# A change to a kernel

A Trainium2 kernel in Tile. Each change is traced through the code before it is run; then its result is given, and at the end why.

## The inputs

From the reference program:

~~~python
D_MODEL = 1024
BATCH = 1
SEQ = 512
DEPTH = 2
HEAD_DIM = 64
MIX_WIDTH = D_MODEL
A_HEADS = 4
DIFF_QK_DIM = HEAD_DIM // 2
DIFF_V_DIM = HEAD_DIM
B_HEADS = 6
C_HEADS = 6
DILATED_PATTERNS = ((128, 1), (512, 4), (2048, 16))
Q_BLOCK = 128
ROPE_THETA = 10000.0
D_FF = 2816
CONV_WIDTH = 3
NORM_EPS = 1e-6
SUBLN_EPS = 1e-5
FORGET_BIAS_INIT = 4.0
A_Q = A_HEADS * 2 * DIFF_QK_DIM
A_K = A_HEADS * 2 * DIFF_QK_DIM
A_V = A_HEADS * DIFF_V_DIM
B_W = B_HEADS * HEAD_DIM
C_W = C_HEADS * HEAD_DIM
IN_COLS = A_Q + A_K + A_V + 3 * B_W + 3 * C_W + C_HEADS
DEPTH_2 = 1
CHUNK = 64
N_MEM = 256
D_MIX = D_MODEL
D_RNN = D_MIX // 2
D_ATT = D_MIX - D_RNN
N_RNN_BLOCKS = 8
RNN_BLOCK = D_RNN // N_RNN_BLOCKS
CONV_WIDTH_2 = 4
RG_LRU_C = 8.0
N_ATT_HEADS = 8
ATT_HEAD_DIM = D_ATT // N_ATT_HEADS
LEFT_CHUNKS = 8
BAND = (LEFT_CHUNKS + 1) * CHUNK
REL_CLIP = 128
N_XHEADS = 4
XHEAD_DIM = D_MODEL // N_XHEADS
N_GROUPS = 4
EXPERTS_PER_GROUP = 8
N_EXPERTS = N_GROUPS * EXPERTS_PER_GROUP
def setup_inputs(seed=0):
    out = dict(first_inputs(seed))
    for name, value in second_inputs(seed + 1).items():
        if name != "x":
            out[name + "_2"] = value
    return out
def setup_inputs(seed=0):
    import zlib
    import numpy as np
    out = dict(_drawn_inputs(seed))
    spreads = {}
    factors = {'g_attn': 3.802,
     'subln_g': 3.404,
     'g_mlp': 3.593,
     'conv_b': 3.867,
     'rnn_ba_2': 8.0,
     'rnn_bx_2': 4.858,
     'gn_att_w_2': 3.18,
     'ln2_w_2': 8.0,
     'mem_norm_w_2': 8.0,
     'router_group_b_2': 64.0,
     'router_expert_b_2': 38.352,
     'final_norm_w_2': 7.772,
     'ln3_w_2': 8.0}
    for name, (base, spread) in spreads.items():
        noise = np.random.default_rng([zlib.crc32(name.encode()), seed]).standard_normal(out[name].shape)
        drawn = base * np.exp(spread * noise) if base else spread * noise
        out[name] = jnp.asarray(drawn.astype(out[name].dtype))
    for name, factor in factors.items():
        out[name] = (out[name] * factor).astype(out[name].dtype)
    return out
~~~

## The kernel

This version passes the check below. Parts that the changes do not touch are left out, as marked.

~~~python
import math
from contextlib import ExitStack, contextmanager, nullcontext
import numpy as np
import concourse.bass as bass
import concourse.tile as tile
from concourse import mybir
F32 = mybir.dt.float32
F32R = mybir.dt.float32r
I32 = mybir.dt.int32
AF = mybir.ActivationFunctionType
ALU = mybir.AluOpType
PSUM = bass.MemoryType.PSUM
P = 128
T = 512
D = 1024
KD = D // P
NT = T // P
DFF = 2816
KF = DFF // P
HF = KF // 2
# ... lines 21 to 35 left out
    at = [((j + 0.5) / len(l) + 0.2 * (n > 0), n, f) for n, l in enumerate(lists) for j, f in enumerate(l)]
# ... lines 37 to 62 left out
    def __init__(self, B, nk, dim, scale=None, n=T, pool=None):
        self.B, self.nk, self.dim, self.scale, self.n, self.r = B, nk, dim, scale, n, None
# ... lines 65 to 74 left out
        B = self.B
        n = (s.stop - s.start) // P
        ps = B.pst("sum")[:, :n]
# ... lines 78 to 89 left out
class Block:
    def __init__(self, tc, I, ctx):
        self.tc, self.nc, self.I = tc, tc.nc, I
# ... lines 93 to 95 left out
        self.ps = ctx.enter_context(tc.tile_pool(name="ps", bufs=1, space=PSUM))
# ... lines 97 to 100 left out
        self.wp = self.dense2.enter_context(self.pool("wp"))
# ... lines 102 to 127 left out
        raw = self.wp.tile([P, WCH], F32, tag="wr", name="wr", bufs=3)[:, :n]
        pool, nb = (self.wx, 3) if x else (self.wp, 3)
        hi = pool.tile([P, WCH], F32R, tag="wh", name="wh", bufs=nb)[:, :n]
# ... lines 131 to 144 left out
        mm(ps, wh, ah, start=first, stop=False)
        mm(ps, wh, al, start=False, stop=False)
        mm(ps, wl, ah, start=False, stop=last)
# ... lines 148 to 150 left out
        return self.ps.tile([P, T], F32, tag=tag, name=name, bufs=BANKS[tag])
# ... lines 152 to 163 left out
    def fm(self, ps, w, act, s=slice(0, T), ks=None):
# ... lines 165 to 168 left out
        ps = self.acc()
# ... lines 170 to 179 left out
    def residual(self, srcs, act, kt_n, gate, norms, tail=0, pre=lambda: None, after=None, begun=()):
        nc = self.nc
        def done(n, ps, s):
# ... lines 183 to 189 left out
            if after is not None:
                after(n)
        n0 = len(srcs) - tail
        for n, (ps, w) in enumerate(begun):
# ... lines 194 to 227 left out
        return [self.wchunk(src[kp], 4 * n, x) for kp in range(KD // 4)]
    def tt(self, name, n=T):
        return self.tmp.tile([P, T], F32, tag="t", name=name, bufs=5)[:, :n]
    def lnexp(self):
        self.nc.scalar.preload_act_table_set("natural_log_exp_and_others")
    def rsqrt(self, sums, dim, w, eps=None):
        nc = self.nc
        epst, epsv = (self.epsn, 1e-6) if eps is None else eps
        t = self.vec.tile([P, 4, w], F32, name="rs", tag=f"rs{w}", bufs=4)
        v, y, a, r = (t[:, i] for i in range(4))
        nc.scalar.activation(y, sums, AF.Ln, bias=epst, scale=1.0 / dim)
        nc.vector.tensor_scalar(v, sums, 1.0 / dim, epsv, op0=ALU.mult, op1=ALU.add)
        nc.scalar.activation(y, y, AF.Exp, scale=-0.5)
        nc.vector.scalar_tensor_tensor(a, y, -0.5, y, op0=ALU.mult, op1=ALU.mult)
        nc.vector.tensor_mul(a, a, v)
        nc.vector.scalar_tensor_tensor(r, a, 1.5, y, op0=ALU.add, op1=ALU.mult)
        return r
    def spread(self, r, name="R"):
        R = self.pst(name)
        for j in range(r.shape[1]):
            self.nc.tensor.transpose(R[:, j * P:(j + 1) * P], r[:, j:j + 1].to_broadcast([P, P]), self.ident)
        return R[:, :r.shape[1] * P]
    def hslot(self, k, n=T):
        return (self.hp.tile([P, T], F32R, tag=f"hh{k}", name="hh")[:, :n],
                self.hp.tile([P, T], F32R, tag=f"hl{k}", name="hl")[:, :n])
    def apply(self, k, x, s, R, gain, shift=None, slot=None, keep=None):
        nc = self.nc
        hh, hl = slot
        t = self.tt("hn", s.stop - s.start)
        nc.vector.scalar_tensor_tensor(t, x[:, s], gain[:, k:k + 1], R, op0=ALU.mult, op1=ALU.mult)
        if shift is None:
            nc.scalar.copy(hh[:, s], t)
            nc.vector.tensor_sub(hl[:, s], t, hh[:, s])
        else:
            nc.scalar.activation(hh[:, s], t, AF.Identity, bias=shift[:, k:k + 1])
            nc.vector.scalar_tensor_tensor(hl[:, s], t, shift[:, k:k + 1], hh[:, s], op0=ALU.add, op1=ALU.subtract)
        if keep is not None:
            keep(k, t, s)
    def gsplit(self, src, g, slot):
        nc = self.nc
        nc.scalar.activation(slot[0], src, AF.Identity, scale=g)
        nc.vector.scalar_tensor_tensor(slot[1], src, g, slot[0], op0=ALU.mult, op1=ALU.subtract)
    def spread_to(self, r, t):
        self.nc.scalar.copy(t, self.spread(r))
        return t
    def normed(self, norm, gain, shift=None, keep=None, ahead=AHEAD):
        slots = [self.hslot(k) for k in range(KD)]
        def act_of(hf):
            with self.tc.high_priority(offset=ahead):
                R = self.spread(norm.rstd(hf))
                for k in range(KD):
                    self.apply(k, self.x[k], HALF[hf], R, gain, shift, slots[k], keep)
            return slots
        return slots, act_of
    def mod_begin(self, layer):
        nc = self.nc
        mod = self.vec.tile([P, 48], F32, name="mod", tag="mod", bufs=2)
        bm = self.vec.tile([P, 48], F32, name="bm", tag="bm", bufs=2)
        nc.sync.dma_start(out=bm, in_=self.I["b_mod"][layer])
        return mod, bm
    def mod_part(self, layer, mod, bm, cols, pool=None):
        nc = self.nc
        for j in cols:
            if pool is None:
                w = self.wp.tile([P, WCH], F32, tag="wr", name="wm", bufs=3)[:, :D]
            else:
                w = pool.tile([P, D], F32, tag="wm", name="wm", bufs=4)
            nc.sync.dma_start(out=w, in_=self.I["w_mod"][layer, j])
            nc.vector.scalar_tensor_tensor(w, w, 1.0, self.scb, op0=ALU.mult, op1=ALU.mult, accum_out=mod[:, j:j + 1])
            nc.vector.tensor_add(mod[:, j:j + 1], mod[:, j:j + 1], bm[:, j:j + 1])
    def score(self, i, pairs, bias, st, m=0):
        nc = self.nc
        n = (i + 1) * P
        ps = self.bank("s", "s")[:, :n]
        q = slice(i * P, (i + 1) * P)
        for a, (qs, ks) in enumerate(pairs):
            nc.tensor.matmul(ps, qs[:, q], ks[:, :n], start=a == 0, stop=a == len(pairs) - 1)
        e = self.at.tile([P, n], F32, tag=f"e{i}", name="e", bufs=2)
        lo, den = st[:, m, 0, i:i + 1], st[:, m, 1, i:i + 1]
        nc.vector.tensor_tensor_reduce(out=e, in0=ps, in1=bias, scale=1.0, scalar=3e38,
# ... lines 308 to 314 stand in the diff
        def s(i, m):
            e = self.score(i, pairs[m], bias_of(i), st, m)
            two.append(e)
            if m < len(pairs) - 1:
                return
            nc.vector.reciprocal(st[:, :len(pairs), 1, i], st[:, :len(pairs), 1, i])
            p[i] = two[0]
            if lam is not None:
                nc.vector.tensor_mul(st[:, 1, 1, i:i + 1], st[:, 1, 1, i:i + 1], lam)
                nc.scalar.mul(e, e, st[:, 1, 1, i:i + 1])
                nc.vector.scalar_tensor_tensor(p[i], p[i], st[:, 0, 1, i:i + 1], e, op0=ALU.mult, op1=ALU.subtract)
            else:
                if i == NT - 1:
                    nc.scalar.mul(e, e, st[:, 0, 1, i:i + 1])
# ... lines 329 to 335 stand in the diff
        groups = [(0,), (1, 3), (2,)]
        at, hl, po = {}, {}, []
        def turn(g):
            pt, c = self.pst(), 0
            for j in g:
                at[j] = c
                for i in range(j, NT):
                    nc.tensor.transpose(pt[:, c:c + P], p[i][:, j * P:(j + 1) * P], self.ident)
                    c += P
            ph = self.at.tile([P, T], F32R, tag="ph", name="ph", bufs=2)[:, :c]
            pl = self.at.tile([P, T], F32R, tag="pl", name="pl", bufs=2)[:, :c]
            self.split(pt[:, :c], ph, pl)
            hl[g] = (ph, pl)
        def product(g):
            if not po:
                po.append(self.bank("pv", "pv"))
            for h in hl[g]:
                for j in g:
                    n = (NT - j) * P
                    nc.tensor.matmul(po[0][:, j * P:], v_of(j), h[:, at[j]:at[j] + n], start=j == 0 and h is hl[g][0],
                                     stop=h is hl[g][1] and j == groups[-1][-1])
        def end():
            product(groups[2])
            t = self.tt("ot")[:64]
            nc.scalar.copy(t, po[0][64:128, :])
            nc.vector.tensor_add(out, po[0][0:64, :], t)
            if after is not None:
                after()
        def mid(a):
            turn(groups[a])
            product(groups[a - 1])
        return [lambda: turn(groups[0]), lambda: mid(1), lambda: mid(2), end]
    def tm_pieces(self, groups, ntt=NT):
        mm = self.nc.tensor.matmul
        todo, slow = [], []
        ws = None
        for gi, (src, n, act, each, end, more) in enumerate(groups):
            ws = ws if ws is not None else self.wtm(src, n)
            nws = None
            for tt in range(ntt):
                s = slice(tt * P, (tt + 1) * P)
                ps = self.acc()[:, :n]
                for k in range(KD):
                    wh, wl = ws[k // 4]
                    ah, al = act[k]
                    w = slice(k % 4 * n, (k % 4 + 1) * n)
                    mm(ps, ah[:, s], wh[:, w], start=k == 0, stop=False)
                    mm(ps, ah[:, s], wl[:, w], start=False, stop=False)
                    mm(ps, al[:, s], wh[:, w], start=False, stop=k == KD - 1)
                    if k == KD - 1:
                        each(tt, ps)
                    if k % 2:
                        yield True
                    if k % 2 and (tt > 0 or k > 4):
                        l = todo if todo and k in (1, 5) else slow
                        if l:
                            yield l.pop(0)() or True
                if tt == 1 and gi + 1 < len(groups):
                    nws = [self.wchunk(groups[gi + 1][0][0], 4 * groups[gi + 1][1])]
            if nws is not None:
                with self.tc.high_priority(offset=AHEAD):
                    nws.append(self.wchunk(groups[gi + 1][0][1], 4 * groups[gi + 1][1]))
            ws = nws
            todo += end()
            slow += more()
        todo += slow
        while todo:
            yield todo.pop(0)() or True
    def operands(self, qk, kind, qscale, out, mark, second=None):
        nc = self.nc
        d = 32 if kind == "A" else 64
        n = P // d
        op = lambda: self.at.tile([P, T], F32R, tag="op", name="op", bufs=self.nop)
        S = []
        def turned(a):
            pt = self.pst()
            for tt in range(NT):
                nc.tensor.transpose(pt[:, tt * P:(tt + 1) * P], qk[tt][:, a * P:(a + 1) * P], self.ident)
            return pt
        def queries():
# ... lines 416 to 454 left out
    def qk_copy(self, ps, r=None):
# ... lines 456 to 462 left out
        for tt, ps in enumerate(pss):
# ... lines 464 to 469 left out
def first_block(B, debug=None):
# ... lines 471 to 473 left out
    nc, I = B.nc, B.I
# ... lines 475 to 503 left out
        for j, ps in enumerate(B.linear_tm(I["xv_w"][c], mn, ntt=2)):
# ... lines 505 to 508 left out
def first_block_(B, const, debug):
    tc, nc, I = B.tc, B.nc, B.I
    B.scb = const.tile([P, D], F32, name="scb")
    B.epss = const.tile([P, 1], F32, name="epss")
# ... lines 513 to 550 left out
    B.strip = B.cload("strip", [P, T], const)
    B.bbias = B.cload("bbias", [P, T], const)
    B.ropeA = B.cload("ropeA", [P, NT, 2, 32], const)
    B.ropeB = B.cload("ropeB", [P, NT, 2, 64], const)
    B.ltri = B.cload("ltri1", [P, P], const)
    B.oneblk = B.cload("oneblk", [P, 2], const)
    wb = pro
    for layer in range(2):
# ... lines 559 to 567 left out
        nc.sync.dma_start(out=lp.rearrange("p a b -> p (a b)"), in_=bcast(I["lam"][layer], 128))
# ... lines 569 to 576 left out
        lam = lv[:, 2:3]
# ... lines 578 to 587 left out
        with B.pool("op") as op:
            o = [op.tile([P, T], F32, name=f"o{k}") for k in range(KD)]
            with B.pool("at") as at:
                B.at, B.nop = at, 14
                begun, oh = attention(B, layer, h, first, o, lam, sg, fb, late, I["w_out"][layer])
# ... lines 593 to 616 left out
        with B.pool("mlp") as mp:
            z = {}
            for f in range(KF):
# ... lines 620 to 628 left out
                                               op0=ALU.mult, op1=ALU.add)
                if f > 0:
                    pu = B.linear_fm(up[f], h, KD)
                last = nc.scalar.activation(y, y, AF.Silu)
                nc.vector.tensor_mul(y, y, pu)
                zh = mp.tile([P, T], F32R, tag=f"zh{f % HF}", name="zh")
                zl = mp.tile([P, T], F32R, tag=f"zl{f % HF}", name="zl")
                B.split(y, zh, zl)
                z[f % HF] = (zh, zl)
                if layer == 0:
                    late(1)
                    if f % 2 == 1:
                        B.mod_part(1, *mods[1], range(f // 2 * 48 // 11, (f // 2 + 1) * 48 // 11))
                down = [I["w_down"][layer, f // HF, n] for n in range(KD)]
                if f == HF - 1:
                    for n in range(KD):
                        ps = B.linear_fm(down[n], z, HF)
                        nc.vector.scalar_tensor_tensor(B.x[n], ps, mod[:, 40 + n:41 + n], B.x[n],
                                                       op0=ALU.mult, op1=ALU.add)
                elif f == KF - 1:
                    with tc.issue_after(last.ins):
                        B.lnexp()
                    if layer == 0:
                        got = B.residual(down, z, HF, mod[:, 40:48], nms, 1, lambda: B.wtm(I["w_qkv"][1, 0], x=True))
                    else:
                        h2 = [B.hslot(k) for k in range(KD)]
                        B.residual(down, z, HF, mod[:, 40:48], nms, after=None if debug is not None else
                                   lambda n: B.gsplit(B.x[n], gg[:, n:n + 1], h2[n]))
        nm = nms[0]
        if debug is not None and layer == debug[1] and debug[0] == "x":
            for k in range(KD):
                nc.sync.dma_start(out=I["dbg"][k], in_=B.x[k])
            wb.close()
            return
    return nms, gf, h2, wb
def log1p_exp_neg(nc, a, e, u):
    nc.scalar.activation(e, a, AF.Exp, scale=-1.0)
    nc.vector.tensor_scalar(u, e, 1.0, None, op0=ALU.add)
    nc.scalar.activation(a, u, AF.Ln)
    nc.vector.tensor_scalar(u, u, -1.0, None, op0=ALU.add)
    nc.vector.tensor_sub(u, e, u)
    nc.scalar.activation(e, a, AF.Exp, scale=-1.0)
    nc.vector.tensor_mul(u, u, e)
    nc.vector.tensor_add(a, a, u)
def attention(B, layer, h, first, o, lam, sg, fb, late, w_out):
    tc, nc, I, at = B.tc, B.nc, B.I, B.at
    w = I["w_qkv"][layer]
    B.acc_set(False)
    strip_of = lambda i: B.strip[:, T - (i + 1) * P:]
    bbias_of = lambda i: B.bbias[:, T - (i + 1) * P:]
    V, qk, QK, st = {}, {}, {}, {}
    fz = at.tile([P, NT, 6], F32, tag="fz", name="fz", bufs=1)
    def decayed(f, S, M2, S2):
        nc.gpsimd.tensor_copy(S2[:64], S[:64])
        nc.gpsimd.tensor_copy(S2[64:66], B.ones[64:66, :1].to_broadcast([2, T]))
        nc.scalar.copy(M2[64:66], st["f"][f // 4][32 * (f % 4):32 * (f % 4) + 2])
        return S2[:66], M2[:66]
    def unit(u):
        qk[u], QK[u] = [], []
        def each(tt, ps):
            if u < 5:
                cs, d = (B.ropeA, 32) if u < 2 else (B.ropeB, 64)
                qk[u].append(B.rope(ps[:, :256], d, cs[:, tt]))
            else:
                qk[u].append(B.qk_copy(ps))
            if u == FU:
                nc.vector.tensor_add(fz[:, tt], ps[:, 256:], fb)
        def end():
            return B.operands(qk[u], "A" if u < 2 else "B", -(32 ** -0.5) if u < 2 else -0.125, QK[u], f"q{u}",
                              (lambda j, *a: decayed(2 * u - 10 + j, *a)) if u >= 5 else None)
        src = I["w_c0"][layer] if u == FU else w[u - (u > FU)]
        return src, 262 if u == FU else 256, h, each, end, (lambda: forget_rows(B, fz, st)) if u == FU else list
    def values(c):
        def each(tt, ps):
            if tt == 0:
                V[c] = [at.tile([P, 4, 2, 64], F32R, tag=f"v{j}", name="v", bufs=2) for j in range(NT)]
            B.v_split([ps], V[c][tt:])
        return w[7 + c], 256, h, each, lambda: [lambda: f"v{c}"], list
    def head(hd):
        u, s = hd // 2, hd % 2
# ... lines 709 to 716 stand in the diff
            oh.append(B.hslot(k))
            B.split(o[k], *oh[k])
        for k in range(6):
            ready(k)
        yield True
        for n in range(3):
            begun.append((B.acc() if n < 2 else B.bank("s", "s"), B.wtile(w_out[n], KD)))
            for k in range(6):
                B.fm(*begun[n], oh, ks=[k])
                yield True
            if n == 1:
                yield "o6"
                ready(6)
                for a in range(2):
                    B.fm(*begun[a], oh, ks=[6])
                    yield True
        B.fm(*begun[2], oh, ks=[6])
        yield True
    def pieces():
        yield from B.tm_pieces([unit(1), unit(2), values(1), unit(3), unit(4), values(2), unit(5), unit(6),
                                values(3), unit(7)])
        yield from ends()
    for tt, ps in enumerate(first):
        u0 = unit(0) if tt == 0 else u0
        u0[3](tt, ps)
    turns = u0[4]()
    v0 = values(0)
    for tt, ps in enumerate(B.linear_tm(v0[0], h)):
        v0[3](tt, ps)
        for f in turns[tt * len(turns) // NT:(tt + 1) * len(turns) // NT]:
            f()
    with tc.manual_schedule(engines={mybir.EngineType.PE}):
        fill = Filler(pieces(), 192)
        left, more = [], []
        for _ in range(LEAD):
            fill.step()
        for g in range(17):
            if g < 16:
                if g % 2 == 0 and g:
                    fill.upto(f"q{g // 2}")
                steps, rest = head(g)
            else:
                steps, rest = [], []
            if g % 4 == 1:
                fill.upto(f"v{g // 4}") if g > 1 else None
            mods = [lambda: late(1)] * MODS[g]
            fill.weave(interleave(steps, left, more, mods), sum(SHARE[:g + 1]) / sum(SHARE) if g < 14 else 1 + (g - 13) / 24)
            left = rest
            more = subln(B, o[g // 2 - 1], sg) if g in (2, 4) else []
        fill.rest()
    oh.append(B.hslot(7))
    B.split(o[7], *oh[7])
    return begun, oh
def subln(B, o, sg):
    nc = B.nc
    st = {}
    def sums():
        sq = B.tt("sq")
        nc.scalar.activation(sq, o, AF.Square)
        ps = B.pst("sum")[:, :2 * NT]
        for j in range(NT):
            nc.tensor.matmul(ps[:, 2 * j:2 * j + 2], sq[:, j * P:(j + 1) * P], B.oneblk, start=True, stop=True)
        r = B.rsqrt(ps, 64, 2 * NT, (B.epss, 1e-5))
        st["w"] = w = B.tt("rw")
        nc.vector.tensor_copy(w.rearrange("p (a d) -> p a d", d=64), r[:, :, None].to_broadcast([P, 2 * NT, 64]))
    def scale():
        w = st["w"]
        R = B.pst("R")
        for j in range(NT):
            nc.tensor.transpose(R[:, j * P:(j + 1) * P], w[:, j * P:(j + 1) * P], B.ident)
        nc.vector.scalar_tensor_tensor(o, o, sg, R, op0=ALU.mult, op1=ALU.mult)
    return [sums, scale]
def forget_rows(B, fz, st):
    nc, at = B.nc, B.at
    sm = lambda nm, dt=F32: at.tile([P, NT, 6], dt, tag=nm, name=nm, bufs=1)
    f2 = lambda t: t.rearrange("p a b -> p (a b)")
    hl, ts = [], {}
    out = st["f"] = []
    def logs():
        a, e, u = sm("fa"), sm("fe"), sm("fu")
# ... lines 797 to 804 left out
        ps = B.pst()[:, :NT * 6]
# ... lines 806 to 826 left out
def second_block_dense(B, first, h3, debug=None):
    tc, nc, I = B.tc, B.nc, B.I
# ... lines 829 to 831 left out
    with ExitStack() as xs:
# ... lines 833 to 856 left out
        for hd in range(4):
            es = []
            st = xa.tile([P, 2, NT], F32, tag="st", name="st", bufs=4)
            for i in range(NT):
                ps = B.bank("s", "s")[:, :256]
                s = slice(i * P, (i + 1) * P)
                for a in range(2):
                    k = 2 * hd + a
# ... lines 865 to 883 left out
            for n in range(2):
                ps = B.bank("pv", "pv")
                f = slice((2 * hd + n) * P, (2 * hd + n + 1) * P)
                for j in range(2):
                    B.mm3(ps, vm[j][0][:, f], vm[j][1][:, f], *pt2[j], j == 0, j == 1)
                oh.append(B.hslot(2 * hd + n))
# ... lines 890 to 892 left out
    B.residual([I["xo_w"][n] for n in range(KD)], oh, KD, None, [nm], after=h3())
    return nm
def mixer2(B, first):
    tc, nc, I = B.tc, B.nc, B.I
# ... lines 897 to 1015 left out
def chunk_attention(B, at, h, r12, gn, ya, nr, Rr, st):
    tc, nc, I = B.tc, B.nc, B.I
    w = I["w_qkv2"]
    V, qk, QK, Y = {}, {}, {}, {}
    def unit(u):
        qk[u], QK[u] = [], []
        return (w[u], 256, h, lambda tt, ps: qk[u].append(B.qk_copy(ps, r12[:, tt:tt + 1])),
                lambda: B.operands(qk[u], "B", -0.125, QK[u], f"q{u}"), list)
# ... lines 1024 to 1029 left out
    def head(hd):
        u, s = hd // 2, hd % 2
        if s == 0:
            Y[u] = at.tile([P, T], F32, tag="y", name="y", bufs=2)
        sb = at.tile([P, T], F32, tag="strip", name="strip", bufs=2)
        nc.sync.dma_start(out=sb, in_=I["rel"][hd])
        nc.vector.tensor_scalar(sb, sb, -1.0, None, op0=ALU.mult)
        nc.vector.memset(sb[0:64, T - 64:], BIG)
        def after():
            if u == 0:
                B.spread_to(nr.rstd(), Rr)
                st["na"] = Norm(B, 4, 512)
            st["na"].add(u, Y[u], slice(0, T))
            B.gsplit(Y[u], gn[:, 4 + u:5 + u], ya[u])
        return B.head([QK[u][s]], lambda i: sb[:, T - (i + 1) * P:],
                      lambda j: V[hd // 4][j][:, hd % 4], Y[u][s * 64:(s + 1) * 64], after=after if s else None)
    u0, v0 = unit(0), values(0)
    for tt, ps in enumerate(B.linear_tm(u0[0], h)):
        u0[3](tt, ps)
    turns = u0[4]()
    for tt, ps in enumerate(B.linear_tm(v0[0], h)):
# ... lines 1051 to 1053 left out
    with tc.manual_schedule(engines={mybir.EngineType.PE}):
        fill = Filler(B.tm_pieces([unit(1), unit(2), values(1), unit(3)]), 72)
        left = []
        for g in range(9):
            steps, rest = [], []
            if g < 8:
                if g % 2 == 0 and g:
                    fill.upto(f"q{g // 2}")
                steps, rest = head(g)
            if g == 5:
                fill.upto("v1")
            fill.weave(interleave(steps, left), (g + 1) / 6)
# ... lines 1066 to 1079 left out
        nc, I = B.nc, B.I
        self.B = B
        wr = mp.tile([P, KD, 36], F32, name="wrt")
        self.wh = mp.tile([P, KD, 36], F32R, name="wrh")
# ... lines 1084 to 1092 left out
        self.slot = mp.tile([P, 1], F32, name="slot")
# ... lines 1094 to 1119 left out
        B, nc, small, mp = self.B, self.B.nc, self.small, late
        self.late = late
        ps = self.ps
# ... lines 1123 to 1204 left out
class Experts:
    def __init__(self, B, er, hd, y2, nr, nh, nw=2):
        self.B, self.er0, self.er, self.hd, self.y2, self.nr, self.nh, self.nw = B, er, er, hd, y2, nr, nh, nw
# ... lines 1208 to 1212 left out
    def gather(self, i, ix):
        self.B.nc.gpsimd.indirect_dma_start(out=self.gx[i], out_offset=None, in_=self.hd[:, :],
# ... lines 1215 to 1219 left out
            return self.er0.tile([P, D], F32, tag="wr", name="ewr", bufs=self.nr)
        return self.er.tile([P, D], F32, tag="wr", name="ewr", bufs=self.nr1)
    def halves(self, raw):
        nc = self.B.nc
        hi = self.er.tile([P, D], F32R, tag="wh", name="ewh", bufs=self.nh)
# ... lines 1225 to 1233 left out
        self.B.nc.sync.dma_start(out=raw, in_=src)
        return self.halves(raw)
    def run(self, i, gu, dn, sidx, w, r, y=None, then=lambda: None):
        B, nc, wk = self.B, self.B.nc, self.wk
# ... lines 1238 to 1289 left out
def overflow(B, rt, ex, mp, hd, y2):
    tc, nc, I = B.tc, B.nc, B.I
# ... lines 1292 to 1296 left out
    with tc.If(rv > CAP):
        with tc.tile_pool(name="ov", bufs=1) as ov:
            one = Experts(B, ov, hd, y2, 1, 1, 1)
# ... lines 1300 to 1352 left out
def moe_block(B, dense, out):
    tc, nc, I = B.tc, B.nc, B.I
    with ExitStack() as cx:
        dr = cx.enter_context(tc.tile_pool(name="dr", bufs=1, space=bass.MemoryType.DRAM))
        hd = dr.tile([T, D], F32, name="hd")
# ... lines 1358 to 1361 left out
        def h3():
            st["ex"] = Experts(B, cx.enter_context(B.pool("er0", side="right")), hd, y2, NRAW, NH)
# ... lines 1364 to 1370 left out
            def after(n):
# ... lines 1372 to 1384 left out
                if n % 2:
                    c = slice((n - 1) * P, (n + 1) * P)
                    for d, t in ((hd, ht), (y2, xt)):
                        nc.gpsimd.dma_start(out=d.rearrange("(t p) d -> p t d", p=P)[:, :, c], in_=t)
            return after
# ... lines 1390 to 1393 left out
        with tc.high_priority(offset=AHEAD):
# ... lines 1395 to 1400 left out
        with tc.high_priority(offset=AHEAD):
# ... lines 1402 to 1404 left out
        overflow(B, rt, ex, late, hd, y2)
# ... lines 1406 to 1467 left out
def build(tc, I, out):
    with ExitStack() as ctx:
        dr = ctx.enter_context(tc.tile_pool(name="drm", bufs=1, space=bass.MemoryType.DRAM))
        B = Block(tc, I, ctx)
        B.kd = dr.tile([KD, P, 256], F32, name="kd")
        B.vd = dr.tile([2, P, D], F32, name="vd")
# ... lines 1474 to 1477 left out
        B.nc.sync.dma_start(out=B.I["dbg"][k], in_=B.x[k])
# ... lines 1479 to 1508 left out
def layout1(i):
# ... lines 1510 to 1523 left out
    A["lam"] = i["diff_lambda"].reshape(2, 1, 128)
# ... lines 1525 to 1578 left out
    wr = np.concatenate([g("router_group_w")[0], g("router_expert_w")[0].transpose(1, 0, 2).reshape(D, NE)], 1)
# ... lines 1580 to 1596 left out
    arrays, I = {}, {}
# ... lines 1598 to 1601 left out
        I[name] = nc.dram_tensor(f"in_{name}_dram", a.shape, F32, kind="ExternalInput").ap()
# ... lines 1603 to 1607 left out
~~~

## The check

Each version is built for the chip and then run in the instruction-level simulator with its race detector on. The run must end, and the outputs must be finite and agree with the reference within bounds. A version can fail by a data race, a semaphore race, a deadlock, NaN or inf, wrong values, a read of memory that it has not written, or a refusal by the build. The simulator fills memory that was never written with NaN and refuses most reads of bytes that still belong to an earlier tile. Tile gives a tile its slot at its first write; tiles of one tag take their slots in the order in which the code first writes them, while other ready work may be reordered; a deadlock over slots is found when the kernel is built.

## Change 1, to the kernel above

~~~diff
--- before.py
+++ after.py
@@ -308,7 +308,7 @@
                                        op0=ALU.add, op1=ALU.min, accum_out=lo)
         nc.scalar.activation(e, e, AF.Exp, bias=lo, scale=-1.0, accum_out=den)
         return e
-    def head(self, pairs, bias_of, v_of, out, lam=None, after=None):
+    def head(self, pairs, bias_of, v_of, out, lam=None, after=None, down=True):
         nc = self.nc
         st = self.at.tile([P, 2, 2, NT], F32, tag="st", name="st", bufs=4)
         p, two = {}, []
@@ -329,7 +329,7 @@
                 else:
                     nc.vector.tensor_scalar(e, e, st[:, 0, 1, i:i + 1], None, op0=ALU.mult)
             two.clear()
-        steps = [lambda i=i, m=m: s(i, m) for i in range(NT) for m in range(len(pairs))]
+        steps = [lambda i=i, m=m: s(i, m) for i in (reversed(range(NT)) if down else range(NT)) for m in range(len(pairs))]
         return steps, self.pv(p, v_of, out, after)
     def pv(self, p, v_of, out, after):
         nc = self.nc
@@ -709,8 +709,8 @@
         v = lambda j: V[hd // 4][j][:, hd % 4]
         out = o[u][s * 64:(s + 1) * 64]
         if u < 2:
-            return B.head(QK[u][2 * s:2 * s + 2], strip_of, v, out, lam)
-        return B.head([QK[u][s]], bbias_of if u < 5 else strip_of, v, out)
+            return B.head(QK[u][2 * s:2 * s + 2], strip_of, v, out, lam, down=False)
+        return B.head([QK[u][s]], bbias_of if u < 5 else strip_of, v, out, down=hd > 4)
     oh, begun = [], []
     def ends():
         def ready(k):
~~~

### Trace

1. The hunks in order.
   - `head` gains a parameter `down=True`. No buffer changes.
   - `steps` now walks `i` as 3, 2, 1, 0 when `down` is true, else 0, 1, 2, 3. Touched: the order of first writes of tags `e0` to `e3` (`bufs=2` each), the bank `"s"`, and columns of `st`.
   - In `attention`, heads with `u < 2` (hd 0 to 3) pass `down=False`; the others pass `down=hd > 4`, so hd 4 ascends and hd 5 to 15 descend. `chunk_attention` is not edited and takes the default, so all its 8 heads descend.

2. Is the iterator legal? `for i in (reversed(range(NT)) if down else range(NT)) for m in range(len(pairs))` evaluates the outer iterable once; the inner range restarts for each `i`. With one pair the list has 4 lambdas, with `i=i, m=m` bound by default. Step count stays 4, so `interleave` receives lists of unchanged length. This closes on the bound defaults.

3. Does `s(i, m)` rely on ascending `i`? For one pair: `e = self.score(...)`, `two.append(e)`, `m < 0` is false, the reciprocal acts on `st[:, :1, 1, i]`, `p[i] = two[0]`, scaling, `two.clear()`. `p` is a dictionary keyed by `i`, so order is immaterial. The scalar branch `if i == NT - 1` chooses ScalarE for i=3 whenever it runs. `st` columns are written per `i`: `lo` at `[:, 0, 0, i]`, `den` at `[:, 0, 1, i]`, each by its own accumulator before `activation` or `reciprocal` reads it. No column of another `i` is read.

4. Scores. For i=3, n=512, q is columns 384 to 512, keys `[:, :512]`; bias `strip[:, 0:]` of width 512. For i=0, n=128, bias `[:, 384:]` of width 128. These shapes depend only on `i`. Each score matmul starts with `start=a == 0` in its own `"s"` tile of up to 512 fp32, one bank. Tile gives the next score a slot after the earlier reader releases it; the size changing from 512 to 128 does not matter, since the tile is allocated at [P, T] and sliced.

5. When does `pv` read `p`? `turn(g)` reads `p[i]` for `i` in `range(j, NT)`; `turn((0,))` needs p[0..3], all of them. It is in `rest`, which becomes `left` in the next trip of the loop, after `fill.weave(interleave(steps, left, ...))` of the current trip has run all `steps`. The body of `weave` is left out, but ascending order also needs p[3], the final step, before `turn(groups[0])`. In either order the turns need all four, so no KeyError is introduced.

6. Slots: are two buffers of `e{i}` still enough? In trip g, head g's steps are interleaved with head g-1's four turns.
   - One pair, ascending: e0 of head g is written at the first step, while e0 of head g-1 is live. Two slots hold both.
   - Head g-2's e tiles had their last reads in trip g-1: `mid(2)` is the last turn, reading p[2] and p[3] for group `(2,)`. All of that is issued before trip g.
   - Descending: e3 of head g is first written first; its slot belonged to head g-2, whose reads ended in trip g-1.
   
   So a tag has at most the tiles of heads g and g-1, two in all.

7. What of the two-pair heads, where each `i` needs two `e{i}` tiles for one head? For hd 0 to 3, steps are (0,0), (0,1), (1,0), ... and the first map's tile is `p[i]`, live until its turns, while the second is freed after the subtraction. In trip g, `e0` needs slots for: head g-1's p[0] (live until `turn((0,))`) plus two of head g. That is three against two, so the third must wait for head g-1's transposes. PE is under `manual_schedule`, so PE order is the emission order. With 8 steps and 4 turns the interleave keys `(j + 0.5) / len + 0.2 * (n > 0)` give step keys 0.0625, 0.1875, 0.3125, ... and turn keys 0.325, 0.575, 0.825, 1.075. Ascending, (0,1) stands before `turn((0,))`: its score matmul precedes the turn on PE, and its `e` write waits for the turn. The next score matmuls, (1,0) at 0.3125, need an `"s"` bank. These heads are unchanged by `down=False`, so this tightness is the old one, and is passing as it was.

8. The boundary heads. Trip 4: head 4 (one pair, ascending) with turns of head 3. Each tag needs one free slot at head 4's write: slots hold head 3's p[i], and the second is head 3's freed map. The subtraction has been emitted in trip 3, so it is free. Trip 5: head 5 descends with head 4's turns; the other slot was head 3's p[i]. Head 3's last reader of e3 is `mid(2)`, emitted in trip 4. Its first step's e3 therefore waits only on earlier PE instructions. No cycle.

9. In trip 5 `more` is empty; in trips 2 and 4 it holds `subln`, with `g in (2, 4)`, next to heads 2, 4, both ascending. `o[u]` is written in `end`, unaffected by the order. `decayed` and `QK` readiness rest on `fill.upto(f"q{g // 2}")`, run before `head(g)`; scores use all of `ks[:, :n]`, and at i=3 the full 512 columns at once. Does any QK land per column? `turned` fills all NT tiles before the label, as `upto` runs the operand pieces to their mark; the operand body is left out.

10. `fill.upto("v{g // 4}")` runs after `head(g)` for g=5, 9, 13 and before the turns of head g-1 are woven. `V` is read by `product`, whose position among the pieces does not change.

11. `chunk_attention`: `sb` is written by DMA, negated, and `memset(sb[0:64, T - 64:], BIG)` before any step. At i=3 first, `sb[:, 0:]` covers the memset columns 448 to 512; all are emitted before, and Tile tracks the dependence. `strip` has `bufs=2`: head g's four scores read it in trip g, head g-2's ended in trip g-2. The order is immaterial.

12. PE waits: with descending order, the last score of a trip is the 128-wide one, so the e0 chain finishes sooner before `turn((0,))` of the next trip. The row-wise arithmetic is identical, so values agree exactly. Nothing found. The riskiest new access is head 5's first write of `e3`, into the slot of head 3, closed by `mid(2)` in trip 4. Forecast: the reordering passes.

Verdict before the run: it passes the check (chance of passing: 93 in 100).

### Result

The version passed the check. It also gave the right result on a Trainium2 chip.

## Why change 1 passed

A near version deadlocked:

~~~text
DeadlockException: Deadlock detected!
Tile wh_1779 (needed by I-1782, InstTensorCopy from kernel.py::133) is waiting for a slot of tag 'wh' (without tag= or offset=, a tile's tag is its name) of pool 'wp' (bufs=3); all of that tag's slots are held by wh_1397, wh_1507, wh_1660.
Tile wr_2163 (needed by I-2166, InstDMACopy from kernel.py::132) is waiting for a slot of tag 'wr' (without tag= or offset=, a tile's tag is its name) of pool 'wp' (bufs=3); all of that tag's slots are held by wr_1778, wr_1925, wr_2030.
Tile e_1560 (needed by I-1561, InstCustomDveAnt from kernel.py::307) is waiting for a slot of tag 'e3' of pool 'at' (bufs=2); all of that tag's slots are held by e_1366, e_1528.
[cut]
~~~

From that version to this one:

~~~diff
--- before.py
+++ after.py
@@ -309,5 +309,5 @@
         nc.scalar.activation(e, e, AF.Exp, bias=lo, scale=-1.0, accum_out=den)
         return e
-    def head(self, pairs, bias_of, v_of, out, lam=None, after=None):
+    def head(self, pairs, bias_of, v_of, out, lam=None, after=None, down=True):
         nc = self.nc
         st = self.at.tile([P, 2, 2, NT], F32, tag="st", name="st", bufs=4)
@@ -330,5 +330,5 @@
                     nc.vector.tensor_scalar(e, e, st[:, 0, 1, i:i + 1], None, op0=ALU.mult)
             two.clear()
-        steps = [lambda i=i, m=m: s(i, m) for i in reversed(range(NT)) for m in range(len(pairs))]
+        steps = [lambda i=i, m=m: s(i, m) for i in (reversed(range(NT)) if down else range(NT)) for m in range(len(pairs))]
         return steps, self.pv(p, v_of, out, after)
     def pv(self, p, v_of, out, after):
@@ -710,6 +710,6 @@
         out = o[u][s * 64:(s + 1) * 64]
         if u < 2:
-            return B.head(QK[u][2 * s:2 * s + 2], strip_of, v, out, lam)
-        return B.head([QK[u][s]], bbias_of if u < 5 else strip_of, v, out)
+            return B.head(QK[u][2 * s:2 * s + 2], strip_of, v, out, lam, down=False)
+        return B.head([QK[u][s]], bbias_of if u < 5 else strip_of, v, out, down=hd > 4)
     oh, begun = [], []
     def ends():
~~~

Slots of `e{i}` decide it, a rule of the code (`bufs=2`) and the message.

A two-map head writes two `e{i}` tiles per `i` while the previous head's `p[i]` awaits its transposes, so the second waits for a turn. The key line in `interleave` puts eight steps at 0.0625, 0.1875 and so on, four turns at 0.325, 0.575, 0.825, 1.075. Ascending, (0,1), (1,1) and (2,1) each have one score before the releasing turn; (3,1), at 0.9375, follows `mid(2)`.

Descending, (3,1) at 0.1875 needs the slot that `mid(2)` releases at 0.825, with five scores between in the manually scheduled PE order. These need `"s"` banks, while (3,1) and, at 0.4375, (2,1) each keep one until `mid(2)` frees a slot for the `e` tile that its reader writes; with two banks the PE would stop at (1,0), before `mid(2)`. The bank count is left out, but the message fits: e_1560 waits for tag 'e3', held by e_1366 and e_1528, likely the previous head's `p[3]` and this head's first map. The 'wh' and 'wr' waits are likely consequences of the stalled PE.

`lam, down=False` prevents that. One-map heads write one tile per `i`: with the previous head's `p[i]`, two slots suffice in either order. `down=hd > 4` also keeps head 4 ascending; whether it must is not run.

The trace in hindsight. The forecast was right. Step 6 decided it with two tiles per tag for one-map heads; step 7 found three against two in two-map heads and saw that `down=False` keeps their old order. It did not work out the descending case that the near version shows.

Step 9 is false: "In trip 5 `more` is empty; in trips 2 and 4 it holds `subln`". `more` is assigned after `fill.weave`, so subln is woven in trips 3 and 5, the latter beside descending head 5. It works on `o[1]`, finished by head 3's `end` in trip 4, so nothing breaks.

Steps 5 and 9 leaned on left-out bodies of `weave` and `operands`; the pass settles those doubts for this version.

To carry over. When the order in which a head writes its tiles is reversed, find for each tag the turn that frees the awaited slot, and count the scores that the fixed PE order places before that turn; check heads with two tiles per tag apart from those with one.
